# A change to a kernel

A Trainium2 kernel in raw Bass. Each change is traced through the code before it is run; then its result is given, and at the end why.

## The inputs

From the reference program:

~~~python
D_MODEL = 1024
BATCH = 1
SEQ = 256
DEPTH = 2
DEC_BATCH = 8
DEC_SEQ = 4
PAST_LEN = 2048
PAGE_SIZE = 128
N_BRANCH = 4
BRANCH_WIDTH = D_MODEL // N_BRANCH
EPS = 1e-6
GLA_HEADS = 4
GLA_HEAD_K = BRANCH_WIDTH // GLA_HEADS // 2
GLA_HEAD_V = BRANCH_WIDTH // GLA_HEADS
GLA_GATE_RANK = 16
GLA_GATE_TAU = 16.0
GLA_CHUNK = 32
MLA_HEADS = 4
MLA_NOPE_DIM = 64
MLA_ROPE_DIM = 32
MLA_V_DIM = BRANCH_WIDTH // MLA_HEADS
MLA_Q_LORA = 256
MLA_KV_LORA = 128
ROPE_THETA = 10000.0
Q_BLOCK = 128
RWKV_HEADS = 4
RWKV_HEAD = BRANCH_WIDTH // RWKV_HEADS
RWKV_DECAY_LORA = 64
RWKV_A_LORA = 64
RWKV_GATE_LORA = 128
RWKV_LN_EPS = 64e-5
MLSTM_HEADS = 4
MLSTM_HEAD_QK = BRANCH_WIDTH // MLSTM_HEADS
MLSTM_HEAD_V = BRANCH_WIDTH // MLSTM_HEADS
MLSTM_CHUNK = 64
MEM_LEN = 256
CA_HEADS = 4
CA_HEAD_DIM = D_MODEL // CA_HEADS
D_FF = 2816
CONV_W = 3
GLA_SIZES = (GLA_HEADS * GLA_HEAD_K, GLA_HEADS * GLA_HEAD_K, GLA_HEADS * GLA_HEAD_V, GLA_GATE_RANK, GLA_HEADS * GLA_HEAD_V)
~~~

The reference program's inputs, by name, type and shape:

~~~text
x_prompt: float32 [1, 256, 1024]
x_sample: float32 [8, 4, 1024]
mem_prompt: float32 [1, 256, 1024]
cache_ckv: float32 [2, 160, 128, 128]
cache_kpe: float32 [2, 160, 128, 32]
page_table: int32 [8, 16]
cache_mem_k: float32 [2, 8, 256, 4, 256]
cache_mem_v: float32 [2, 8, 256, 4, 256]
state_gla: float32 [2, 8, 4, 32, 64]
state_rwkv: float32 [2, 8, 4, 64, 64]
state_rwkv_shift: float32 [2, 8, 1024]
state_mlstm_c: float32 [2, 8, 4, 64, 64]
state_mlstm_n: float32 [2, 8, 4, 64]
state_mlstm_m: float32 [2, 8, 4]
state_conv: float32 [2, 8, 2, 2816]
norm_pre_mix: float32 [2, 1024]
norm_post_mix: float32 [2, 1024]
norm_pre_ca: float32 [2, 1024]
norm_post_ca: float32 [2, 1024]
norm_pre_ffn: float32 [2, 1024]
norm_post_ffn: float32 [2, 1024]
w_in: float32 [2, 1024, 7352]
gla_w_gate2: float32 [2, 16, 128]
gla_b_gate: float32 [2, 128]
gla_norm: float32 [2, 64]
mla_norm_q: float32 [2, 256]
mla_norm_kv: float32 [2, 128]
mla_w_uq: float32 [2, 256, 384]
mla_w_uk: float32 [2, 4, 128, 64]
mla_w_uv: float32 [2, 4, 128, 64]
rwkv_mu: float32 [2, 1024]
rwkv_w0: float32 [2, 256]
rwkv_w2: float32 [2, 64, 256]
rwkv_a0: float32 [2, 256]
rwkv_a2: float32 [2, 64, 256]
rwkv_g2: float32 [2, 128, 256]
rwkv_k_k: float32 [2, 256]
rwkv_k_a: float32 [2, 256]
rwkv_r_k: float32 [2, 4, 64]
rwkv_ln_w: float32 [2, 256]
rwkv_ln_b: float32 [2, 256]
mlstm_i_bias: float32 [2, 4]
mlstm_f_bias: float32 [2, 4]
mlstm_norm: float32 [2, 256]
w_branch: float32 [2, 4, 256, 1024]
w_out: float32 [2, 1024, 1024]
ca_norm_mem: float32 [2, 1024]
ca_w_q: float32 [2, 1024, 1024]
ca_w_k: float32 [2, 1024, 1024]
ca_w_v: float32 [2, 1024, 1024]
ca_w_o: float32 [2, 1024, 1024]
ffn_w_up: float32 [2, 1024, 5632]
ffn_conv_w: float32 [2, 3, 2816]
ffn_conv_b: float32 [2, 2816]
ffn_w_down: float32 [2, 2816, 1024]
~~~

## The kernel

This version passes the check below. Parts that the changes do not touch are left out, as marked.

~~~python
from contextlib import ExitStack
import numpy as np
import concourse.bass as bass
from concourse import mybir
F32 = mybir.dt.float32
I32 = mybir.dt.int32
ALU = mybir.AluOpType
ACT = mybir.ActivationFunctionType
AX = mybir.AxisListType
P = 128
D = 1024
KD = D // P
L = 2
TP, NB, TS = 256, 8, 4
NS = NB * TS
N = TP + NS
PAGES, PAGE = 16, 128
KV_SLOTS = 5
# ... lines 19 to 23 left out
CH = 64
NCH = TP // CH
TT = [(0, 128), (128, 128), (256, NS)]
# ... lines 27 to 44 left out
for _name, _n in (("gate2", 128), ("uq", 2 * 512), ("uk", 2 * 128), ("uv", 4 * 64), ("wa", 256), ("g2", 256)):
    MAT[_name] = _v
    _v += _n
NMAT = _v
# ... lines 49 to 55 stand in the diff
NCON = _v
SLOT = 16
RING = 5
ROW = 160
# ... lines 60 to 64 left out
def plan():
    tiles, at = [], 0
    def add(stage, index, n, reader, hold=False):
        nonlocal at
        tiles.append((stage, index, at, n, reader))
        if not hold:
            at += n
    for j in range(NF):
        add("in", j, KD, "act")
    at += (-at) % SLOT
    for i in range(3):
        add("in_tok", i, 4 * KD, "act", hold=i < 2)
    for stage, d, n in MIXING:
        add(stage, (d, n), *((KD, "act") if stage == "gate" else (2, "dve")))
    for j in range(KD):
        add("mem_k", j, KD, "act")
    for stage in ("mem_v0", "out", "mem_v1", "ca_q", "ca_o"):
        if stage in ("mem_v0", "mem_v1"):
            add(stage, 0, 4 * KD, "act", hold=True)
# ... lines 84 to 131 left out
PLACE = {stage: k * TIMES[series] for series, stages in STAGES.items() for k, stage in enumerate(stages)}
def program(nc, t_in, t_out):
    with ExitStack() as ctx:
# ... lines 135 to 137 left out
        def S(name):
            name = SERIES.get(name, name)
            if name not in sems:
                sems[name] = ctx.enter_context(nc.semaphore(name))
            return sems[name]
        def at(name, n=1):
            return S(name), n + PLACE.get(name, 0)
# ... lines 145 to 148 left out
        pages = sb("pages", [1, NB * PAGES], I32)
        X = sb("x_residual", [P, KD, N])
        H = sb("h_normed", [P, KD, N])
        O = sb("o_branches", [P, KD, N])
        SQ = sb("squares", [P, KD, N])
        PR = sb("projected", [P, RW, N])
        RE = sb("rwkv_projected", [P, 8, EXT])
# ... lines 156 to 162 stand in the diff
        def carve(word, *shape):
            n = int(np.prod(shape))
            assert word + n <= WORK, (word, n)
            a = work[:, word:word + n]
            if len(shape) == 2:
                a = a.rearrange("p (a b) -> p a b", a=shape[0])
            elif len(shape) == 3:
                a = a.rearrange("p (a b c) -> p a b c", a=shape[0], b=shape[1])
            return a, word + n
        def C(name, n=None, rows=P, r0=0):
            n = {"ident": P, "ones": P}.get(name, 1) if n is None else n
            return con[r0:r0 + rows, CON[name]:CON[name] + n]
# ... lines 175 to 178 left out
        ident = C("ident")
        eps, eps_r, one = C("eps"), C("eps_r"), C("one")
        kv, w0 = [], 0
        for i in range(KV_SLOTS - 1):
            a, w0 = carve(w0, PAGES, ROW)
            kv.append(a)
        lent = ring[:, LENT % RING:LENT % RING + 2, :].rearrange("p a b -> p (a b)")
        kv.append(lent[:, 0:PAGES * ROW].rearrange("p (g r) -> p g r", g=PAGES))
        g0 = w0
        g_t1, w0 = carve(g0, N)
        g_t2, w0 = carve(w0, N)
        g_t3, w0 = carve(w0, N)
        g_cum, w0 = carve(w0, N)
        g_eb, w0 = carve(w0, N)
        g_enb, w0 = carve(w0, N)
        g_ebe, w0 = carve(w0, N)
        g_q, w0 = carve(w0, N)
        g_k, w0 = carve(w0, N)
        g_ke, w0 = carve(w0, N)
        g_ktok, w0 = carve(w0, 3, P)
        g_att, w0 = carve(w0, 3, 512)
        sqf = SQ[:, :, :].rearrange("p a b -> p (a b)")
        g_vb = sqf[:, 0:4 * NB * 64].rearrange("p (h n) -> p h n", h=4)
        g_st, w0 = carve(w0, NCH + 1, 64)
        g_ra, w0 = carve(w0, 2, N)
        g_s0, w0 = carve(w0, NB, 64)
        g_s1, _ = carve(g0, NB, 64)
        m_cqn, w0 = carve(g0, 2, N)
        m_qn, w0 = carve(w0, 2, N)
        m_rr, w0 = carve(w0, 2, N)
        m_ta, w0 = carve(w0, N)
        m_tb, w0 = carve(w0, N)
        m_kt, _ = carve(g0, 4, 512)
        m_ck, w0 = carve(w0, N)
        m_cktok, w0 = carve(w0, 3, P)
# ... lines 214 to 221 stand in the diff
        m_p = [sqf[:, i * 1024:(i + 1) * 1024].rearrange("p (h s) -> p h s", h=4) for i in range(2)]
        m_pt, _ = carve(g0, 2, 4, P)
        m_mx, m_nm, m_sum, m_rec = ([sqf[:, 2048 + 8 * k + 4 * i:2052 + 8 * k + 4 * i] for i in range(2)] for k in range(4))
        m_ps = sqf[:, 0:512]
        m_pts = sqf[:, 512:1024].rearrange("p (i r) -> p i r", i=4)
# ... lines 227 to 237 stand in the diff
        l_x, l_t = O[:, 2, :], O[:, 3, :]
        l_fe, l_ie, l_me = (prf[:, k * EXT:(k + 1) * EXT] for k in range(3))
        l_nm = l_fe[:, 0:N]
# ... lines 241 to 244 left out
        l_g, w0 = carve(m_end, N)
        l_mo, w0 = carve(w0, 1 + NB)
        l_m0, w0 = carve(w0, NB)
        assert L_WORK + 8500 <= m_end
        w0 = L_WORK
        l_gw, w0 = carve(w0, 24)
        l_kw, w0 = carve(w0, 3, 256)
        l_w, w0 = carve(w0, 4, 416)
        l_vb, w0 = carve(w0, 4, NB * 64)
        l_c0, w0 = carve(w0, 2, NB * 64)
        l_n0, w0 = carve(w0, 2, NB)
        l_nbc, w0 = carve(w0, 2, NB, 64)
        l_so, w0 = carve(w0, 2, NB)
        l_qw, w0 = carve(w0, 2, NS)
        l_den, w0 = carve(w0, 2, N)
        l_h, w0 = carve(w0, 2, N)
        l_r, w0 = carve(w0, 2, N)
        l_cp, w0 = carve(w0, 2, 64)
        l_np, w0 = carve(w0, 2)
        r_tw, w0 = carve(0, N)
        r_sg, w0 = carve(w0, N)
        r_s, w0 = carve(w0, 2, N)
        r_a, w0 = carve(w0, 2, N)
        r_g, w0 = carve(w0, 2, N)
        r_kk, w0 = carve(w0, 2, N)
        r_t, w0 = carve(w0, 2, N)
        r_cs, w0 = carve(w0, 2, N)
        r_csx, w0 = carve(w0, 2, N)
        r_cse, w0 = carve(w0, 2, N)
        r_rk, w0 = carve(w0, 2, N)
        r_al, w0 = carve(w0, 2, N)
        r_be, w0 = carve(w0, 2, N)
        r_ka, w0 = carve(w0, 2, N)
        r_rh, w0 = carve(w0, 2, N)
        r_bo, w0 = carve(w0, 2, N)
        r_d = work[:, w0 - 5 * 2 * N:w0 - 5 * 2 * N + 8 * (EXT - 1)].rearrange("p (a b) -> p a b", a=8)
        r_tok, w0 = carve(w0, 4, 256)
        r_at, w0 = carve(w0, 4, P)
        r_tm, w0 = carve(w0, 4, P)
        r_tt, w0 = carve(w0, 4, P)
        r_x, w0 = carve(w0, 4, P)
        r_off, w0 = carve(w0, 4, P)
        r_bt, w0 = carve(w0, 4, P)
        r_rb, w0 = carve(w0, 4, P)
        r_rkm, w0 = carve(w0, 4, P)
        r_bv, w0 = carve(w0, 256)
        r_gt, w0 = carve(w0, 2, P)
        r_u, w0 = carve(w0, 256)
        r_st, w0 = carve(w0, 2, 64)
        r_s0, w0 = carve(w0, 2, NB * 64)
        r_ub = prf[:, 0:2048].rearrange("p (h n) -> p h n", h=4)
        r_vb = prf[:, 2048:4096].rearrange("p (h n) -> p h n", h=4)
        r_sh, w0 = carve(w0, 8, 1 + NB)
        r_tok2, w0 = carve(w0, 4, 256)
        r_bv2, w0 = carve(w0, 256)
        r_gt2, w0 = carve(w0, 2, P)
# ... lines 301 to 308 left out
        c_mem, w0 = carve(0, KD, MEM)
        c_mkt, w0 = carve(w0, KD, MEM)
        c_mv, w0 = carve(w0, 2, D)
# ... lines 312 to 316 left out
        c_pts, w0 = carve(w0, NB, 2, P)
        c_mx, w0 = carve(w0, 8)
        c_nm, w0 = carve(w0, 8)
        c_sum, w0 = carve(w0, 8)
        c_rec, w0 = carve(w0, 8)
# ... lines 322 to 325 left out
        f_f, w0 = carve(0, KF, N)
        f_a, w0 = carve(w0, 2, EXC)
        f_c, w0 = carve(w0, 2, EXC - 2)
        f_s, w0 = carve(w0, KF, 2 * NB)
        f_o, w0 = carve(w0, KF, 2 * (1 + NB))
        def per_batch(ap, n):
            return ap.rearrange("p (b t) -> p b t", t=n)
        def smp(ap):
            return per_batch(ap[:, TP:N], TS)
# ... lines 335 to 358 left out
        with nc.Block() as block:
            @block.sync
            def _(sp):
                sp.dma_start(con[:, :], t_in["const"]).then_inc(S("load_once"), 16)
                sp.dma_start(X[:, :, :], t_in["x"]).then_inc(S("load_once"), 16)
# ... lines 364 to 366 left out
            def _(act):
                act.wait_ge(S("load_once"), 48)
                for k in range(KD):
                    nc.scalar.activation(SQ[:, k, :], X[:, k, :], ACT.Square).then_inc(S("first_sq"), 1)
# ... lines 371 to 381 left out
        with nc.Fori(0, L) as layer:
# ... lines 383 to 392 left out
            with nc.Block() as block:
                @block.sync
                def _(sp):
# ... lines 396 to 400 left out
                    def cache(b):
                        at_b = [sp.value_load(pages[0:1, b * PAGES + p:b * PAGES + p + 1], min_val=0, max_val=POOL - 1)
                                for p in range(PAGES)]
                        if b >= KV_SLOTS:
                            sp.wait_ge(*at("mla_pv", b - KV_SLOTS + 1))
                        for p, page in enumerate(at_b):
                            src = t_in["pool"][bass.ds(layer, 1), bass.ds(page, 1)].rearrange("o g p a -> (o g p) a")
                            sp.dma_start(kv[b % KV_SLOTS][:, p, :], src).then_inc(S(f"kv_full{b % KV_SLOTS}"), 16)
# ... lines 409 to 417 left out
                    sp.wait_ge(*at("mla_pv", KV_SLOTS))
# ... lines 419 to 469 left out
                def _(pe):
                    mm = nc.tensor.matmul
                    def add(out, lhs, rhs):
                        return mm(out, lhs, rhs, start=False, stop=True, skip_group_check=True)
                    def put(out, lhs, rhs):
                        return mm(out, lhs, rhs, start=True, stop=True, skip_group_check=True)
                    def turn(out, in_):
                        k = in_.shape[0]
                        return nc.tensor.transpose(out, in_, ident[0:k, 0:k])
                    fences = [0]
                    def fence(ins):
                        fences[0] += 1
                        ins.then_inc(S("rows_free"), 1)
                        pe.wait_ge(*at("rows_free", fences[0]))
# ... lines 484 to 511 left out
                    def sum_squares(name, ks=range(KD), sq=SQ):
                        for k in ks:
                            pe.wait_ge(*at(name + "_sq", k + 1))
                            last = mm(ps[:, 7, 0:sq.shape[2]], C("ones"), sq[:, k, :], start=k == 0, stop=k == KD - 1)
# ... lines 516 to 528 left out
                        .then_inc(S("gla_z"), 1)
                    for g, t in tiles_of("in_tok"):
                        c0, n = TT[t[1]]
                        gemm(g, None, lhs=lambda k: H[:, k, c0:c0 + n])
# ... lines 533 to 546 stand in the diff
                        b0 = 64 * odd
                        for h in range(4):
                            r = slice(32 * h, 32 * h + 32)
                            for c in range(odd, NCH, 2):
                                last = put(ps[r, 4, c * 64:(c + 1) * 64], g_ktok[b0:b0 + 64, c // 2, r],
                                           VT[b0:b0 + 64, c // 2, h * 64:(h + 1) * 64])
                        if not odd:
                            fence(last)
                    for h in range(4):
                        r = slice(32 * h, 32 * h + 32)
                        last = put(ps[r, 5, :], g_ktok[0:NS, 2, r], g_vb[0:NS, h, :])
                    last.then_inc(S("gla_ds"), 1)
# ... lines 559 to 577 stand in the diff
                    for j in range(2):
                        last = put(ps[:, j, 0:N], C("blk64", P), SQ[:, j, :])
                    last.then_inc(S("gla_ss"), 1)
                    pe.wait_ge(*at("mla_sq"))
                    mm(ps[:, 2, 0:N], C("ones"), O[:, 5, :], start=True, stop=False)
                    mm(ps[:, 2, 0:N], C("ones"), O[:, 6, :], start=False, stop=True)
                    put(ps[:, 3, 0:N], C("ones"), O[:, 7, :]).then_inc(S("mla_ss"), 1)
                    pe.wait_ge(*at("mla_cq"))
                    for j in range(4):
                        for k in range(2):
                            last = mm(ps[:, 2 + j, 0:N], M("uq", k * 512 + j * P, k * 512 + (j + 1) * P), m_cqn[:, k, :],
# ... lines 589 to 591 left out
                    for i, (c0, n) in enumerate(TT):
                        last = turn(ps[0:n, 6, i * P:(i + 1) * P], m_ck[:, c0:c0 + n])
# ... lines 594 to 600 left out
                    for qt in range(2):
                        nk = (qt + 1) * P
                        q = slice(qt * P, (qt + 1) * P)
                        for h in (0, 2, 1, 3):
                            if h == 1:
                                fence(last)
                            r = slice(32 * h, 32 * h + 32)
                            out = ps[:, 2 * qt + h // 2, h % 2 * 256:h % 2 * 256 + nk]
                            put(out, m_ql[:, h, q], m_ck[:, 0:nk])
                            add(out, m_qp[r, q], m_kp[r, 0:nk])
                            last = add(out[:, q], ident, C("bias_tok", P))
                        last.then_inc(S("mla_s"), 1)
                    for qt in range(2):
                        pe.wait_ge(*at("mla_pn", qt + 1))
                        for b in range(qt + 1):
                            for h in range(4):
                                last = turn(ps[:, 4 + b, h * P:(h + 1) * P], m_p[qt][:, h, b * P:(b + 1) * P])
# ... lines 618 to 620 left out
                            pe.wait_ge(*at("mla_olc"))
                        for h in range(4):
                            for b in range(qt + 1):
                                last = mm(ps[:, 6, h * P:(h + 1) * P], m_cktok[:, b, :], m_pt[:, b, h, :],
# ... lines 625 to 638 stand in the diff
                            pe.wait_ge(*at("rotated_packed", b + 1))
                        if n >= 2:
                            pe.wait_ge(*at("pages_copied", n - 1))
                        for i in range(4):
# ... lines 643 to 655 stand in the diff
                        turn(ps[0:1, 7, 0:P], m_top[:, g:g + 1]).then_inc(S("mla_topt"), 1)
                    def maxima_back(g):
                        pe.wait_ge(*at("mla_max_s", g + 1))
                        turn(ps[:, 7, P:P + 1], m_row).then_inc(S("mla_maxt"), 1)
                    def attend(g):
                        pe.wait_ge(*at("mla_p_s", g + 1))
                        for i in range(4):
# ... lines 663 to 696 stand in the diff
                    maxima(g)
                    maxima_back(g)
                    attend(g)
                    outputs(g)
                    pe.wait_ge(*at("mla_ols", NB // 2))
# ... lines 702 to 707 left out
                    for i, (c0, n) in enumerate(TT):
                        turn(ps[0:n, 0, i * 8:i * 8 + 4], l_g[0:4, c0:c0 + n])
                        turn(ps[0:n, 0, i * 8 + 4:i * 8 + 8], l_rows[0:4, L_WE + c0:L_WE + c0 + n])
                    for hp in range(2):
                        sel = C("sel_p", 2 * P, 4)[:, hp * P:(hp + 1) * P]
# ... lines 713 to 715 left out
                    for i, (c0, n) in enumerate(TT):
                        for hp in range(2):
                            c = i % 2 * 256 + hp * P
                            last = turn(ps[0:n, 4 + i // 2, c:c + P], PR[:, MK + hp, c0:c0 + n])
# ... lines 720 to 791 left out
                    def rw_pairs(i):
                        c0, n = TT[i]
# ... lines 794 to 852 left out
                    for c in range(NCH):
# ... lines 854 to 859 left out
                        for h, r, hp in halves:
                            hc = slice(h * 64, (h + 1) * 64)
                            last = mm(ps[s, 0, hc], r_tt[i][s, h, s], r_bv[i][s, hc], start=h == 0, stop=c == 0,
                                      skip_group_check=True)
# ... lines 864 to 870 left out
                        tok = r_tok[i]
# ... lines 872 to 1018 left out
                def _(act):
                    step = Steps(act, "act_step")
                    A = nc.scalar.activation
                    def copy(out, in_, signal=None):
                        step(A(out, in_, ACT.Copy), signal)
                    def wait(name, n=1):
                        act.wait_ge(*at(name, n))
# ... lines 1026 to 1097 left out
                    def exps(g):
                        wait("mla_nm", g + 1)
                        step(A(m_ps, ps[:, g, :], ACT.Exp, bias=m_top[:, g:g + 1], scale=SCALE_MLA, accum_out=m_sums[:, 0:1]))
                        step(A(m_po, m_own[:, NS * g:NS * g + NS], ACT.Exp, bias=m_top[:, g:g + 1], scale=SCALE_MLA,
                               accum_out=m_sums[:, 1:2]), "mla_p_s")
# ... lines 1103 to 1105 left out
                    for b in range(NB):
                        if b == 3:
                            wait("ml_rows")
                            step(A(l_rows[0:4, :], l_rows[0:4, :], ACT.Exp), "ml_exp")
                        for j in range(5):
# ... lines 1111 to 1117 stand in the diff
                    exps(NB // 2 - 1)
                    wait("mla_o")
                    copy(O[:, 2:4, :], ps[:, 0:2, 0:N], "mla_done")
                    wait("ml_gw")
# ... lines 1122 to 1141 left out
                    step(A(r_t, r_t, ACT.Exp, bias=C("kk_b"), scale=-0.5), "rw_inv")
# ... lines 1143 to 1265 left out
                def _(dve):
                    step = Steps(dve, "dve_step")
                    v = nc.vector
                    def wait(name, n=1):
                        dve.wait_ge(*at(name, n))
                    def tt(out, a, b, op, signal=None):
                        step(v.tensor_tensor(out, a, b, op), signal)
                    def ts(out, a, s1, s2, op0, op1=None, signal=None):
                        if op1 is None:
                            step(v.tensor_scalar(out, a, s1, None, op0), signal)
                        else:
                            step(v.tensor_scalar(out, a, s1, s2, op0, op1), signal)
                    def stt(out, a, s, b, op0, op1, signal=None):
                        step(v.scalar_tensor_tensor(out, a, s, b, op0, op1), signal)
                    def copy(out, in_, signal=None):
                        step(v.tensor_copy(out, in_), signal)
                    def fill(out, value, signal=None):
                        step(v.memset(out, value), signal)
                    MUL, ADD, SUB, MAX, MIN = ALU.mult, ALU.add, ALU.subtract, ALU.max, ALU.min
# ... lines 1285 to 1289 left out
                    def residual(name):
                        wait(name + "_rstd")
                        step(v.reciprocal(RS[:, :], RS[:, :]))
                        for k in range(KD):
                            tt(O[:, k, :], O[:, k, :], RS[:, :], MUL)
                            tt(X[:, k, :], X[:, k, :], O[:, k, :], ADD, name + "_done")
                    wait("load_vec", 16)
                    step(v.reciprocal(RS, RS))
# ... lines 1298 to 1301 left out
                    fill(RE[:, :, 0:1], 0.0)
                    copy(RE[:, :, 1 + TP:EXT].rearrange("p a (b t) -> p a b t", t=1 + TS)[:, :, :, 0], r_hs[:, :, :], "halo")
                    wait("gla_z")
                    ts(g_t1, ps[:, 4, 0:N], V("gla_b"), None, ADD)
# ... lines 1306 to 1308 left out
                    step(v.tensor_tensor_scan(g_cum, C("reset", N), g_t2, 0.0, MUL, ADD))
                    tt(chunks(g_t2), bc(chunks(g_cum)[:, :, CH - 1:CH], [P, NCH, CH]), chunks(g_cum), SUB)
                    tt(smp(g_t2), bc(smp(g_cum)[:, :, TS - 1:TS], [P, NB, TS]), smp(g_cum), SUB, "gla_cum")
                    wait("gla_exp")
                    stt(g_q, PR[:, GQ, :], 32.0 ** -0.5, g_eb, MUL, MUL)
                    tt(g_k, PR[:, GK, :], g_enb, MUL)
                    tt(g_ke, PR[:, GK, :], g_ebe, MUL, "gla_k")
                    read_done(dve, "in_tok")
                    tt(g_vb.rearrange("p h (b v) -> p h b v", b=NB)[0:NS],
# ... lines 1318 to 1330 stand in the diff
                    copy(g_st[:, 1, :], ps[:, 4, 0:64])
                    for c in range(1, NCH):
                        e = (c + 1) * CH - 1
                        stt(g_st[:, c + 1, :], g_st[:, c, :], g_eb[:, e:e + 1], ps[:, 4, c * 64:(c + 1) * 64], MUL, ADD)
                    tt(g_s1, g_s0, bc(smp(g_eb)[:, :, TS - 1:TS], [P, NB, 64]), MUL)
# ... lines 1336 to 1343 left out
                    stt(m_ck, PR[:, CKV, :], V("norm_kv"), m_rr[:, 1, :], MUL, MUL)
                    tt(m_ta[0:32, :], PR[64:96, MIX1, :], C("cos", N, 32, 64), MUL)
                    tt(m_tb[0:32, :], PR[96:128, MIX1, :], C("sin", N, 32, 96), MUL)
                    tt(m_kp[0:32, :], m_ta[0:32, :], m_tb[0:32, :], ADD)
                    for r in (32, 64, 96):
                        copy(m_kp[r:r + 32, :], m_kp[0:32, :], "mla_norm" if r == 96 else None)
                    wait("mla_q")
                    copy(m_qn, ps[:, 2:4, 0:N])
                    tt(m_ta, ps[:, 4, 0:N], C("cos", N), MUL)
                    tt(m_tb, ps[:, 5, 0:N], C("sin", N), MUL)
# ... lines 1354 to 1370 stand in the diff
                        step(v.tensor_reduce(m_mx[qt].rearrange("p (a b) -> p a b", a=2),
                                             ps[:, 2 * qt:2 * qt + 2, :].rearrange("p a (b s) -> p a b s", b=2)[:, :, :, 0:nk],
                                             AX.X, MAX))
                        ts(m_nm[qt], m_mx[qt], -SCALE_MLA, None, MUL, signal="mla_max")
                    for qt in range(2):
                        nk = (qt + 1) * P
                        wait("mla_p", qt + 1)
                        step(v.reciprocal(m_rec[qt], m_sum[qt]))
                        p = m_p[qt][:, :, 0:nk]
                        tt(p, p, m_rec[qt].rearrange("p (h o) -> p h o", o=1).broadcast_to([P, 4, nk]), MUL, "mla_pn")
                    def pack_rotated(b):
                        wait(f"kv_full{b % KV_SLOTS}", 16 * PAGES * (b // KV_SLOTS + 1))
                        if b >= 2:
                            wait("pages_turned", 5 * (b - 2) + 1)
                        copy(m_kr[b % 2].rearrange("p (g r) -> p g r", r=32), kv[b % KV_SLOTS][:, :, P:ROW], "rotated_packed")
                    pack_rotated(0)
                    pack_rotated(1)
                    ts(l_x[0:4, :], PR[0:4, MIX2, :], V("f_bias", 0, 4), None, ADD)
                    stt(l_t[0:4, :], l_x[0:4, :], -1.0, l_x[0:4, :], MUL, MIN, "ml_abs")
# ... lines 1390 to 1396 stand in the diff
                    ts(ext_prompt(l_ie[0:4]), PR[0:4, MIX1, 0:TP], V("i_bias", 0, 4), None, ADD)
                    ts(ext_sample(l_ie[0:4]), smp(PR[0:4, MIX1, :]), V("i_bias", 0, 4), None, ADD)
                    wait("load_m0", 16)
# ... lines 1400 to 1403 left out
                    copy(ext_sample(l_fe[0:4]), smp(l_x[0:4]))
                    step(v.tensor_tensor_scan(l_me[0:4, :], l_fe[0:4, :], l_ie[0:4, :], 0.0, ADD, MAX))
                    step(v.tensor_tensor_scan(l_b[0:4, :], C("reset_m", N, 4), l_x[0:4, :], 0.0, MUL, ADD))
                    tt(l_nm[0:4, 0:TP], l_b[0:4, 0:TP], ext_prompt(l_me[0:4]), SUB)
                    tt(smp(l_nm[0:4]), smp(l_b[0:4]), ext_sample(l_me[0:4]), SUB)
                    tt(l_g[0:4, 0:TP], ext_prompt(l_ie[0:4]), l_b[0:4, 0:TP], SUB)
                    tt(smp(l_g[0:4]), ext_sample(l_ie[0:4]), smp(l_b[0:4]), SUB)
# ... lines 1411 to 1413 left out
                    tt(per_batch(rows[:, L_WI:L_WI + NS], TS), smp(l_nm[0:4]), bc(m0, [4, NB, TS]), ADD)
                    ts(rows[:, L_WE:L_WE + TP], l_g[0:4, 0:TP], l_nm[0:4, TP - 1:TP], None, ADD)
                    nm_end = smp(l_nm[0:4])[:, :, TS - 1:TS]
                    tt(per_batch(rows[:, L_WE + TP:L_WE + N], TS), smp(l_g[0:4]), bc(nm_end, [4, NB, TS]), ADD)
                    copy(l_mo[0:4, 0:1], l_me[0:4, TP:TP + 1])
# ... lines 1419 to 1432 stand in the diff
                        if g:
                            wait("mla_pv", 2 * g)
                        copy(m_pot, ps[0:NS, 7, 2 * P:3 * P])
                        copy(m_pts, ps[:, 6, :].rearrange("p (i r) -> p i r", i=4), "mla_pts")
# ... lines 1437 to 1450 stand in the diff
                    wait("ml_turned")
                    copy(l_gw[:, 0:16], ps[:, 0, 0:16])
                    copy(l_gw[0:NS, 16:24], ps[0:NS, 0, 16:24], "ml_gw")
                    for i, (c0, n) in enumerate(TT):
                        c = i % 2 * 256
                        tt(l_kw[0:n, i, :].rearrange("p (h k) -> p h k", h=4),
                           ps[0:n, 4 + i // 2, c:c + 256].rearrange("p (h k) -> p h k", h=4),
                           l_gw[0:n, i * 8 + 4:i * 8 + 8].rearrange("p (h o) -> p h o", o=1).broadcast_to([n, 4, 64]), MUL)
# ... lines 1459 to 1461 left out
                    tt(l_vb.rearrange("p h (b v) -> p h b v", b=NB)[0:NS],
                       VT[0:NS, 2, 256:512].rearrange("p (h o v) -> p h o v", h=4, o=1).broadcast_to([NS, 4, NB, 64]),
                       C("batch", NB, NS).rearrange("p (o b u) -> p o b u", o=1, u=1).broadcast_to([NS, 4, NB, 64]), MUL)
                    copy(l_nbc, l_n0.rearrange("p a (b o) -> p a b o", o=1).broadcast_to([P, 2, NB, 64]))
                    tt(r_d, RE[:, :, 0:EXT - 1], RE[:, :, 1:EXT], SUB)
                    for h in range(4):
# ... lines 1468 to 1471 left out
                        for j in (2 * h, 2 * h + 1):
                            stt(SQ[:, j, 0:TP], r_d[:, j, 0:TP], V("mu", j), ext_prompt(RE[:, j, :]), MUL, ADD)
                            stt(smp(SQ[:, j, :]), per_batch(r_d[:, j, TP:EXT - 1], 1 + TS)[:, :, 1:1 + TS], V("mu", j),
# ... lines 1475 to 1485 left out
                    for hp in range(2):
                        c0 = l_c0[:, hp, :].rearrange("p (b v) -> p b v", b=NB)
# ... lines 1488 to 1676 left out
        with nc.Block() as block:
            @block.sync
            def _(sp):
                sp.dma_start(t_out["y"], X[:, :, :]).then_inc(S("store_y"), 16)
# ... lines 1681 to 1687 left out
def constants():
    c = np.zeros((P, NCON), np.float32)
    def put(name, a):
        c[:a.shape[0], CON[name]:CON[name] + a.shape[1]] = a
    i = np.arange(P)
    row, col = i[:, None], i[None, :]
    put("ident", np.eye(P))
    put("ones", np.ones((P, P)))
    put("blk64", (row // 64 == col // 64) * 1.0)
    same, r4, c4 = row // CH == col // CH, row[:NS], col[:, :NS]
    put("upper", (same & (row <= col)) * 1.0)
    put("strict", (same & (row < col)) * 1.0)
# ... lines 1700 to 1702 left out
    for j in range(6):
        s = 1 << j
        later = (row // (2 * s) == col // (2 * s)) & (row // s % 2 == 0) & (col // s % 2 == 1)
        c[:, CON["level"] + j * P:CON["level"] + (j + 1) * P] = later
        if j == 0:
            put("level0", later.T * 1.0)
    put("bias_tok", np.where(col <= row, 0.0, NEG))
    m = np.zeros((P, 416))
# ... lines 1711 to 1721 stand in the diff
        at = CON["sel_p"] + h // 2 * P + h % 2 * 64
        c[h, at:at + 64] = 1
    put("batch", (np.arange(NS)[:, None] // TS == np.arange(NB)[None, :]) * 1.0)
    half = 16
    freq = (np.float32(10000.0) ** (-np.arange(half, dtype=np.float32) / np.float32(half))).astype(np.float32)
    pos = np.concatenate([np.arange(TP), PAGES * PAGE + np.arange(NS) % TS]).astype(np.float32)
    ang = (pos[None, :] * freq[:, None]).astype(np.float32).astype(np.float64)
    put("cos", np.tile(np.cos(ang), (8, 1)))
    put("sin", np.tile(np.concatenate([-np.sin(ang), np.sin(ang)]), (4, 1)))
    first = np.r_[np.arange(TP) % CH == 0, np.arange(NS) % TS == 0]
# ... lines 1732 to 1737 left out
def col(a, n):
# ... lines 1739 to 1745 left out
def stream(i, l):
# ... lines 1747 to 1754 left out
    tok = np.concatenate([w[:, 256:512], w[:, o_ml + 512:o_ml + 768]], 1)
# ... lines 1756 to 1771 left out
def kernel(**inputs):
# ... lines 1773 to 1839 left out
    tok = lambda t: t.transpose(0, 2, 1)
# ... lines 1841 to 1845 left out
    mm = tok(o["ml_m_ps"])
# ... lines 1847 to 1857 left out
~~~

## The check

Each version is built for the chip and then run in the instruction-level simulator with its race detector on. The run must end, and the outputs must be finite and agree with the reference within bounds. A version can fail by a data race, a semaphore race, a deadlock, NaN or inf, wrong values, a read of memory that it has not written, or a refusal by the build. The simulator fills memory that was never written with NaN and refuses most reads of bytes that still belong to an earlier tile. The race detector takes semaphore waits and drains, with what follows from them, as order. Queue order serves between TensorE's matmuls and transposes, except in the row-tile case below; on another engine it does not order a compute instruction's write after an earlier compute instruction's read, whatever the distance. It also counts as data races, when nothing orders them, two engines on one PSUM bank and 32-partition quadrant, reads included; two matmuls from different row tiles of one tiling mode into one bank and quadrant; and two Pool instructions in which different Q7 cores both read or both write the same 16 partitions, the cores being counted from each operand's start partition. A wait on an engine's compute instruction covers its earlier compute instructions. Most reads of SBUF or PSUM bytes last written under another tensor's name are refused, padding included.

## Change 1, to the kernel above

~~~diff
--- before.py
+++ after.py
@@ -49,7 +49,7 @@
 _v, CON = 0, {}
 for _name, _n in (("ident", 128), ("ones", 128), ("blk64", 128), ("upper", 128), ("strict", 128), ("upper_s", NS),
                   ("strict_s", NS), ("level", 6 * 128), ("level0", 128), ("bias_tok", 128), ("bias_m", 416),
-                  ("bias_own", 128), ("sum_own", 64), ("mem_own", NB), ("sel_h", 4 * 128), ("sel_p", 2 * 128), ("batch", NB), ("cos", N), ("sin", N),
+                  ("bias_own", 128), ("sum_own", 128), ("sel_own", 32), ("mem_own", NB), ("sel_h", 4 * 128), ("sel_p", 2 * 128), ("batch", NB), ("cos", N), ("sin", N),
                   ("reset", N), ("reset_m", N), ("eps", 1), ("eps_r", 1), ("one", 1), ("kk_b", 1)):
     CON[_name] = _v
     _v += _n
@@ -156,7 +156,7 @@
         VT = sb("values_by_token", [P, 3, 512])
         RS = sb("rstd", [P, N])[:, :]
         r_hs = sb("rwkv_last_rows", [P, 8, NB])
-        WORK = 17500
+        WORK = 17960
         L_WORK = 8640
         work = sb("work", [P, WORK])
         ps = ctx.enter_context(nc.psum_tensor("banks", [P, 8, 512], F32))
@@ -214,8 +214,8 @@
         m_kp, w0 = carve(w0, N)
         m_qp, w0 = carve(w0, N)
         m_ql, w0 = carve(w0, 4, N)
-        m_qz, w0 = carve(w0, 64 * NB + 48)
-        m_qpz, w0 = carve(w0, 64 * NB)
+        m_qz, w0 = carve(w0, NB // 2, 96)
+        m_qpz, w0 = carve(w0, NB // 2, 288)
         m_ol, w0 = carve(w0, 4, N)
         m_top, w0 = carve(w0, NB // 2)
         m_otop, m_end = carve(w0, NB // 2)
@@ -227,11 +227,12 @@
         m_own = sqf[:, 1024:1024 + P]
         m_po = sqf[:, 1152:1152 + NS]
         m_pot = sqf[0:NS, 1280:1280 + P]
-        m_os = sqf[0:64, 1408:1408 + P]
+        m_os = work[:, g0 + 2048:g0 + 2304]
+        m_selr = sqf[:, 1408:1440]
         m_row = sqf[0:1, 1536:1536 + P]
         m_tops = sqf[0:1, 1664:1664 + NS]
         m_sums = sqf[:, 1700:1702]
-        m_recs = sqf[0:64, 1702:1703]
+        m_recs = sqf[:, 1702:1703]
         m_krt = sqf[:, 1792:2304]
         m_kr = [O[:, :, :].rearrange("p a b -> p (a b)")[:, 4 * N + i * 512:4 * N + (i + 1) * 512] for i in range(2)]
         prf = PR[:, :, :].rearrange("p a b -> p (a b)")
@@ -533,14 +534,12 @@
                     read_done(pe, "in_tok")
                     pe.wait_ge(*at("gla_k"))
                     for i, (c0, n) in enumerate(TT):
-                        last = turn(ps[0:n, 3, i * P:(i + 1) * P], g_ke[:, c0:c0 + n])
+                        last = turn(ps[0:n, 7, i * P:(i + 1) * P], g_ke[:, c0:c0 + n])
                     last.then_inc(S("gla_turned"), 1)
-                    for h in range(4):
-                        r = slice(32 * h, 32 * h + 32)
-                        if h:
-                            fence(last)
-                        for i, (c0, n) in enumerate(TT):
-                            last = put(ps[0:n, i, h * n:(h + 1) * n], g_k[r, c0:c0 + n], g_q[r, c0:c0 + n])
+                    for i, (c0, n) in enumerate(TT):
+                        for h in range(4):
+                            r = slice(32 * h, 32 * h + 32)
+                            last = put(ps[0:n, h, c0:c0 + n], g_k[r, c0:c0 + n], g_q[r, c0:c0 + n])
                     last.then_inc(S("gla_att"), 1)
                     pe.wait_ge(*at("gla_kt"))
                     for odd in range(2):
@@ -559,19 +558,17 @@
                     pe.wait_ge(*at("gla_attm"))
                     pe.wait_ge(*at("gla_state"))
                     o_heads = [(h, slice(32 * h, 32 * h + 32), ps[64 * (h % 2):64 * (h % 2) + 64, 6 + h // 2, :]) for h in range(4)]
-                    for h, r, out in o_heads:
-                        for i, (c0, n) in enumerate(TT[:2]):
-                            last = put(out[:, c0:c0 + n], VT[0:n, i, h * 64:(h + 1) * 64], g_att[0:n, i, h * n:(h + 1) * n])
-                            for c in (2 * i, 2 * i + 1):
-                                if c:
-                                    last = add(out[:, c * CH:(c + 1) * CH], g_st[r, c, :], g_q[r, c * CH:(c + 1) * CH])
+                    for i, (c0, n) in enumerate(TT):
+                        for h, r, out in o_heads:
+                            last = mm(out[:, c0:c0 + n], VT[0:n, i, h * 64:(h + 1) * 64], g_att[0:n, i, h * n:(h + 1) * n],
+                                      start=i == 0, stop=True, skip_group_check=True)
                     fence(last)
-                    for h, r, out in o_heads:
-                        last = put(out[:, TP:N], VT[0:NS, 2, h * 64:(h + 1) * 64], g_att[0:NS, 2, h * NS:(h + 1) * NS])
-                    fence(last)
-                    for h, r, out in o_heads:
-                        for b in range(NB):
-                            j = TP + b * TS
+                    for c in range(1, NCH):
+                        for h, r, out in o_heads:
+                            last = add(out[:, c * CH:(c + 1) * CH], g_st[r, c, :], g_q[r, c * CH:(c + 1) * CH])
+                    for b in range(NB):
+                        j = TP + b * TS
+                        for h, r, out in o_heads:
                             last = add(out[:, j:j + TS], g_s0[r, b, :], g_q[r, j:j + TS])
                     last.then_inc(S("gla_o"), 1)
                     pe.wait_ge(*at("gla_sq"))
@@ -625,14 +622,14 @@
                                           start=b == 0, stop=b == qt)
                         last.then_inc(S("mla_ol"), 1)
                     pe.wait_ge(*at("mla_qs"))
-                    def q_rows(b, k):
-                        c = 64 * b + 48 - 16 * k
-                        return m_qz[:, c:c + 64]
+                    put(ps[:, 7, 0:P], ident, C("bias_own", P))
                     for b in range(NB):
-                        out = ps[64 * (b % 2):64 * (b % 2) + 64, 7, NS * (b // 2):NS * (b // 2) + NS]
-                        mm(out, q_rows(b, 0), m_ck[:, TP:N], start=b < 2, stop=False, skip_group_check=True)
-                        add(out, m_qpz[0:32, 64 * b:64 * b + 64], m_kp[0:32, TP:N])
-                    add(ps[:, 7, 0:P], ident, C("bias_own", P)).then_inc(S("mla_own"), 1)
+                        g, f = b // 2, b % 2
+                        add(ps[0:NS, 7, NS * g:NS * g + NS], m_qz[:, g, 32 * f:32 * f + 32], m_ck[:, TP:N])
+                    for b in range(NB):
+                        g, f = b // 2, b % 2
+                        last = add(ps[0:NS, 7, NS * g:NS * g + NS], m_qpz[0:32, g, P * f:P * f + 32], m_kp[0:32, TP:N])
+                    last.then_inc(S("mla_own"), 1)
                     def turns(b, j):
                         n = 5 * b + j
                         if j == 0:
@@ -643,13 +640,12 @@
                             src = kv[b % KV_SLOTS][:, 4 * i + j - 1, 0:P] if j else m_kr[b % 2][:, i * P:(i + 1) * P]
                             last = turn(ps[:, 4 + n % 2, i * P:(i + 1) * P], src)
                         last.then_inc(S("pages_turned"), 1)
-                    def scores(b, j):
-                        out = ps[64 * (b % 2):64 * (b % 2) + 64, b // 2, :]
-                        if j == 0:
-                            pe.wait_ge(*at("pages_copied", 5 * b + 1))
-                            mm(out, m_qpz[:, 64 * b:64 * b + 64], m_krt, start=True, stop=False)
-                        pe.wait_ge(*at("pages_copied", 5 * b + j + 2))
-                        last = mm(out, q_rows(b, j), m_kt[:, j, :], start=False, stop=j == 3)
+                    def scores(b):
+                        g, f = b // 2, b % 2
+                        pe.wait_ge(*at("pages_copied", 5 * b + 5))
+                        mm(ps[:, g, :], m_qpz[:, g, P * f:P * f + P], m_krt, start=f == 0, stop=True, skip_group_check=True)
+                        for j in range(4):
+                            last = add(ps[32 * j:32 * j + 32, g, :], m_qz[:, g, 32 * f:32 * f + 32], m_kt[:, j, :])
                         last.then_inc(S("page_scores"), 1)
                     def maxima(g):
                         pe.wait_ge(*at("mla_top", g + 1))
@@ -663,34 +659,39 @@
                             turn(ps[:, 6, i * P:(i + 1) * P], m_ps[:, i * P:(i + 1) * P])
                         turn(ps[0:NS, 7, 2 * P:3 * P], m_po).then_inc(S("mla_pt_s"), 1)
                         pe.wait_ge(*at("mla_pts", g + 1))
-                        put(ps[0:64, 7, 384:385], C("sum_own", 64), m_sums[:, 0:1])
-                        add(ps[0:64, 7, 384:385], C("sum_own", 64), m_sums[:, 1:2])
+                        put(ps[:, 7, 384:385], C("sum_own", P), m_sums[:, 0:1])
+                        add(ps[:, 7, 384:385], C("sum_own", P), m_sums[:, 1:2])
                         for b in (2 * g, 2 * g + 1):
-                            f = b % 2
-                            out = ps[32 * f:32 * f + 16, 7, P:2 * P]
-                            for p in range(PAGES):
-                                r = 64 * f + 16 * (p % 4)
-                                mm(out, m_pts[:, p // 4, r:r + 16], kv[b % KV_SLOTS][:, p, 0:P], start=p == 0, stop=False)
-                            last = mm(out, m_pot[:, 64 * f:64 * f + 16], m_cktok[0:NS, 2, :], start=False, stop=True)
+                            c = P + P * (b % 2)
+                            for i in range(4):
+                                for j in range(4):
+                                    r = slice(32 * j, 32 * j + 32)
+                                    mm(ps[r, 7, c:c + P], m_pts[:, i, r], kv[b % KV_SLOTS][:, 4 * i + j, 0:P],
+                                       start=i == 0 and b % 2 == 0, stop=True, skip_group_check=True)
+                            last = add(ps[0:NS, 7, c:c + P], m_pot[:, 0:NS], m_cktok[0:NS, 2, :])
                             last.then_inc(S("mla_pv"), 1)
                     def outputs(g):
                         pe.wait_ge(*at("mla_os", g + 1))
-                        turn(ps[:, 7, 0:64], m_os).then_inc(S("mla_ot"), 1)
+                        for f in range(2):
+                            last = put(ps[:, 7, 16 * f:16 * f + 16], m_os[:, P * f:P * f + P], m_selr[:, 16 * f:16 * f + 16])
+                        last.then_inc(S("mla_ot"), 1)
+                    turns(0, 0)
+                    turns(0, 1)
                     for b in range(NB):
                         g = b // 2 - 1
-                        turns(b, 0)
-                        turns(b, 1)
-                        for j in range(4):
-                            if j < 3:
-                                turns(b, j + 2)
-                            scores(b, j)
-                            if b % 2 == 0 and g >= 0:
-                                if j == 0:
-                                    maxima(g)
-                                if j == 1:
-                                    maxima_back(g)
-                            elif b % 2 and g >= 0 and j == 0:
-                                outputs(g)
+                        turns(b, 2)
+                        if b % 2 == 0 and g >= 0:
+                            maxima(g)
+                        elif g >= 0:
+                            outputs(g)
+                        turns(b, 3)
+                        if b % 2 == 0 and g >= 0:
+                            maxima_back(g)
+                        turns(b, 4)
+                        if b + 1 < NB:
+                            turns(b + 1, 0)
+                            turns(b + 1, 1)
+                        scores(b)
                         if b % 2 == 0 and g >= 0:
                             attend(g)
                     g = NB // 2 - 1
@@ -1111,7 +1112,7 @@
                             n = 5 * b + j
                             wait("pages_turned", n + 1)
                             if b:
-                                wait("page_scores", 4 * (b - 1) + max(j, 1))
+                                wait("page_scores", b)
                             copy(m_kt[:, j - 1, :] if j else m_krt, ps[:, 4 + n % 2, :], "pages_copied")
                         if b % 2 == 0 and b:
                             exps(b // 2 - 1)
@@ -1318,13 +1319,13 @@
                        VT[0:NS, 2, 0:256].rearrange("p (h o v) -> p h o v", h=4, o=1).broadcast_to([NS, 4, NB, 64]),
                        C("batch", NB, NS).rearrange("p (o b u) -> p o b u", o=1, u=1).broadcast_to([NS, 4, NB, 64]), MUL)
                     wait("gla_turned")
-                    copy(g_ktok[:, 0:2, :], ps[:, 3, 0:2 * P].rearrange("p (a b) -> p a b", a=2))
-                    copy(g_ktok[0:NS, 2, :], ps[0:NS, 3, 2 * P:3 * P], "gla_kt")
+                    copy(g_ktok[:, 0:2, :], ps[:, 7, 0:2 * P].rearrange("p (a b) -> p a b", a=2))
+                    copy(g_ktok[0:NS, 2, :], ps[0:NS, 7, 2 * P:3 * P], "gla_kt")
                     wait("gla_att")
                     for i, (c0, n) in enumerate(TT):
                         m = C("upper", P) if i < 2 else C("upper_s", NS, NS)
                         tt(g_att[0:n, i, 0:4 * n].rearrange("p (h t) -> p h t", h=4),
-                           ps[0:n, i, 0:4 * n].rearrange("p (h t) -> p h t", h=4),
+                           ps[0:n, 0:4, c0:c0 + n],
                            m.rearrange("p (o t) -> p o t", o=1).broadcast_to([n, 4, n]), MUL, "gla_attm" if i == 2 else None)
                     wait("gla_ds")
                     wait("load_gla", 16)
@@ -1354,17 +1355,19 @@
                     tt(m_qp, m_ta, m_tb, ADD)
                     copy(m_cktok[:, 0:2, :], ps[:, 6, 0:2 * P].rearrange("p (a b) -> p a b", a=2))
                     copy(m_cktok[0:NS, 2, :], ps[0:NS, 6, 2 * P:3 * P], "mla_qn")
-                    qpz = m_qpz.rearrange("p (b k q) -> p b k q", b=NB, k=4)
+                    qpz = m_qpz.rearrange("p g (f z) -> p g f z", f=2)
+                    qz = m_qz.rearrange("p g (f z) -> p g f z", f=2)
+                    def pairs(ap):
+                        return ap[:, TP:N].rearrange("p (g f t) -> p g f t", f=2, t=TS)
                     fill(m_qz, 0.0)
                     fill(m_qpz, 0.0)
                     for h in range(4):
-                        copy(qpz[0:32, :, 0, TS * h:TS * h + TS], smp(m_qp)[32 * h:32 * h + 32])
+                        copy(qpz[0:32, :, :, TS * h:TS * h + TS], pairs(m_qp[32 * h:32 * h + 32]))
                     for k in range(1, 4):
-                        copy(qpz[32 * k:32 * k + 32, :, k, :], qpz[0:32, :, 0, :])
+                        copy(qpz[32 * k:32 * k + 32, :, :, 32 * k:32 * k + 16], qpz[0:32, :, :, 0:16])
                     wait("mla_qlc")
                     for h in range(4):
-                        copy(m_qz[:, 0:64 * NB].rearrange("p (b z) -> p b z", b=NB)[:, :, 48 + TS * h:48 + TS * h + TS],
-                             smp(m_ql[:, h, :]), "mla_qs" if h == 3 else None)
+                        copy(qz[:, :, :, TS * h:TS * h + TS], pairs(m_ql[:, h, :]), "mla_qs" if h == 3 else None)
                     for qt in range(2):
                         nk = (qt + 1) * P
                         wait("mla_s", qt + 1)
@@ -1390,7 +1393,6 @@
                     wait("mla_own")
                     copy(m_own, ps[:, 7, 0:P])
                     step(v.tensor_reduce(m_otop, ps[:, 7, 0:P].rearrange("p (g k) -> p g k", k=NS), AX.X, MAX), "mla_own_max")
-                    fill(m_os, 0.0)
                     pack_rotated(2)
                     fill(l_fe[0:4, :], NEG)
                     fill(l_ie[0:4, :], 0.0)
@@ -1419,14 +1421,13 @@
                     copy(l_mo[0:4, 1:1 + NB].rearrange("p (b o) -> p b o", o=1), ext_sample(l_me[0:4])[:, :, TS - 1:TS])
                     tt(rows[:, L_SO:L_SO + NB].rearrange("p (b o) -> p b o", o=1), m0, nm_end, ADD, "ml_rows")
                     for g in range(NB // 2):
-                        wait("page_scores", 8 * g + 8)
+                        wait("page_scores", 2 * g + 2)
                         step(v.tensor_reduce(m_top[:, g:g + 1], ps[:, g, :], AX.X, MAX))
                         tt(m_top[:, g:g + 1], m_top[:, g:g + 1], m_otop[:, g:g + 1], MAX, "mla_top")
                         wait("mla_topt", g + 1)
-                        step(v.tensor_reduce(m_tops.rearrange("p (f q) -> p f q", f=2),
-                                             ps[0:1, 7, 0:P].rearrange("p (f k q) -> p f q k", f=2, k=4), AX.X, MAX))
-                        copy(m_row.rearrange("p (f k q) -> p f k q", f=2, k=4),
-                             m_tops.rearrange("p (f o q) -> p f o q", f=2, o=1).broadcast_to([1, 2, 4, 16]), "mla_max_s")
+                        step(v.tensor_reduce(m_tops, ps[0:1, 7, 0:P].rearrange("p (k q) -> p q k", k=4), AX.X, MAX))
+                        copy(m_row.rearrange("p (k q) -> p k q", k=4),
+                             m_tops.rearrange("p (o q) -> p o q", o=1).broadcast_to([1, 4, 32]), "mla_max_s")
                         wait("mla_maxt", g + 1)
                         ts(m_top[:, g:g + 1], ps[:, 7, P:P + 1], -SCALE_MLA, None, MUL, signal="mla_nm")
                         wait("mla_pt_s", g + 1)
@@ -1437,14 +1438,13 @@
                         if 2 * g + 3 < NB:
                             pack_rotated(2 * g + 3)
                         wait("mla_pv", 2 * g + 2)
-                        step(v.reciprocal(m_recs, ps[0:64, 7, 384:385]))
-                        ts(m_os[0:16], ps[0:16, 7, P:2 * P], m_recs[0:16], None, MUL)
-                        ts(m_os[32:48], ps[32:48, 7, P:2 * P], m_recs[32:48], None, MUL, signal="mla_os")
+                        step(v.reciprocal(m_recs, ps[:, 7, 384:385]))
+                        ts(m_selr, C("sel_own", 32), m_recs, None, MUL)
+                        copy(m_os, ps[:, 7, P:3 * P], "mla_os")
                         wait("mla_ot", g + 1)
                         j = TP + 2 * TS * g
                         copy(m_ol[:, :, j:j + 2 * TS].rearrange("p h (f t) -> p h f t", f=2),
-                             ps[:, 7, 0:64].rearrange("p (f r) -> p f r", f=2)[:, :, 0:16].rearrange("p f (h t) -> p h f t", h=4),
-                             "mla_ols")
+                             ps[:, 7, 0:32].rearrange("p (f h t) -> p h f t", f=2, h=4), "mla_ols")
                         if 2 * g + 4 < NB:
                             pack_rotated(2 * g + 4)
                     wait("mla_done")
@@ -1711,11 +1711,11 @@
     m[:, 0:128] = m[:, 256:384] = np.where(row <= col, 0.0, NEG)
     m[:NS, 384:416] = np.where(same4 & (r4 <= c4), 0.0, NEG)
     put("bias_m", m)
-    half, part, tok = row // 64, row // 16 % 4, row % TS
+    part, half, tok = row // 32, row // 16 % 2, row % TS
     group, key = np.arange(P)[None, :] // NS, np.arange(P)[None, :] % NS
     put("bias_own", np.where((part == 0) & (key // TS == 2 * group + half) & (key % TS <= tok), 0.0, NEG))
-    col = np.arange(64)[None, :]
-    put("sum_own", ((half == col // 32) & (row % 16 == col % 16)) * 1.0)
+    put("sum_own", (row % 32 == np.arange(P)[None, :] % 32) * 1.0)
+    put("sel_own", (row % 32 == np.arange(32)[None, :]) * 1.0)
     put("mem_own", (row % NS // TS == np.arange(NB)[None, :]) * 1.0)
     for h in range(4):
         c[h, CON["sel_h"] + h * P:CON["sel_h"] + (h + 1) * P] = 1
~~~

### Trace

1. The diff in order.
 - Constants: `sum_own` goes from 64 to 128 columns and `sel_own` (32) is new.
 - `WORK` goes from 17500 to 17960.
 - `m_qz` becomes [4, 96] and `m_qpz` [4, 288]. `m_os` moves to `work`, `m_selr` is new, `m_recs` gets 128 rows.
 - GLA: the `g_ke` turns move to bank 7, attention goes to banks 0-3 with one head each, and three fences are gone. The output matmuls in banks 6 and 7 are reordered with one fence.
 - MLA sample own scores: bank 7, 32 rows, bias put first.
 - `scores(b)` is one call per batch, so `page_scores` counts 1 per batch.
 - `attend` and `outputs` use 32-row column tiles and a selecting matmul.
 - The PE loop has a new order: `turns(b + 1, 0)` and `turns(b + 1, 1)` come before `scores(b)`.
 - ACT waits `page_scores` at b.
 - DVE gets new copies, maxima and normalisation. `fill(m_os, 0.0)` is gone.
 - `constants()` fills the new tables.

2. Space in `work`. `g0` = 4·16·160 = 10240. The m_ carve runs 10816, 11392, 11968, 12256, 12544, 12832, 13216, 13504, 13792, 14944, then `m_qz` to 15328, `m_qpz` to 16480, `m_ol` to 17632 and `m_end` 17640. `l_g`, `l_mo` and `l_m0` end at 17945, below 17960. The assert 8640 + 8500 = 17140 <= 17640 holds. The SBUF total grows by 1840 + 384 bytes; the sizes of `RW` and the vectors are left out, so it cannot be formed.

3. GLA attention. Does dropping the fences let different row tiles meet in one bank? `put(ps[0:n, h, c0:c0 + n], g_k[r, ...], g_q[r, ...])` sends row tile h to bank h only. Each `start=True` clears bits and leaves data, so the three column ranges of a bank survive. DVE reads `ps[0:n, 0:4, c0:c0 + n]` after `gla_att`, and PE meanwhile writes banks 4 and 5. No conflict.

4. GLA output. With i = 0 the start clears bank 6 or 7 on the head's two quadrants. i = 1 and i = 2 find clear bits and overwrite, as the Trainium skill's PSUM page states for a matmul without `first_mm`. i = 2 has K = 32 on row tile 0. The later adds use row tile h, and `fence(last)` stands between. After it, each bank and quadrant sees one row tile. The `gla_kt` wait precedes the reuse of bank 7. This closes.

5. Query layout. `qz` splits 96 into f=2, z=48, so data stands in columns 0..15 and 48..63. Slice 0:32 gives output rows 0..15, and slice 32:64 gives rows 16..31. `qpz` splits 288 into z=144: f = 0 fills 32k..32k+15, f = 1 fills 144+32k.., and slice 128:256 sees those at 16+32k. The last, k = 3, ends at 256. Both `fill` calls cover the zeros.

6. Own scores. The bias put sets bits over bank 7, columns 0:128, and the adds to `ps[0:NS, 7, ...]` accumulate. `bias_own` with part = row // 32 and half = row // 16 % 2 matches rows 0..15 for even b and 16..31 for odd b. Rows 32 and up stay NEG and give exp 0.

7. `scores`. For f = 0 the 128-row matmul starts bank g. For f = 1 it adds, with zeros on the other batch's rows. The adds `ps[32 * j:32 * j + 32, g, :]` match pages 4i + j, and the block-diagonal `m_qpz` matches the `m_krt` partitions. The values are consistent.

8. `m_os` at words 12288..12544 lies past `m_kt` (10240..12288) and over `m_tb`, whose last read is DVE's `tt(m_qp, m_ta, m_tb, ADD)`. It is fully written by `copy(m_os, ps[:, 7, P:3 * P], "mla_os")` before PE reads it, so the removed fill is not needed.

9. Turn and copy pipeline. `turns` waits `pages_copied` n - 1, and ACT waits `page_scores` b. At b = 0, PE does n = 0..4, then n = 5 (needs 4 copies) and n = 6 (needs 5). `scores(0)` needs 5 copies, and none of those waits for a score. Copy n = 5 needs `page_scores` 1, already on its way. At b = 1, n = 7 needs 6 copies, which follow `scores(0)`. That chain alone does not lock.

10. The other wait in `turns`: for j == 0, `pe.wait_ge(*at("rotated_packed", b + 1))`. Can each pack come early enough now that `turns(b + 1, 0)` is pulled ahead? DVE issues `pack_rotated(0)`, `(1)` and `(2)` before its g loop, so the count reaches 3. b = 0 calls `turns(1, 0)`, needing 2. b = 1 calls `turns(2, 0)`, needing 3. Both are met.

11. Iteration b = 2, g = 0 on PE: `turns(2, 2)`, `maxima(0)`, `turns(2, 3)`, `maxima_back(0)`, `turns(2, 4)`, then `turns(3, 0)`, which waits for `rotated_packed` 4. Only after it come `turns(3, 1)`, `scores(2)` and `attend(0)`.

12. The fourth pack is `pack_rotated(2 * g + 3)` at g = 0. In DVE order, before it stand `wait("mla_topt", g + 1)`, `wait("mla_maxt", g + 1)`, the `mla_nm` signal, `wait("mla_pt_s", g + 1)` and the `mla_pts` copy. The first two are served by `maxima(0)` and `maxima_back(0)`. The third needs `mla_pt_s` at 1, incremented only by `turn(ps[0:NS, 7, 2 * P:3 * P], m_po).then_inc(S("mla_pt_s"), 1)` inside `attend(0)`. PE reaches `attend(0)` only after `turns(3, 0)`.

13. Could another signal lift `rotated_packed` to 4? Each pack makes one signal, and its index 3 is printed in the g loop, behind that wait. Before the change `turns(3, 0)` opened iteration b = 3, after `attend(0)`, so the order held. Now PE waits for DVE's pack 3 while DVE waits for PE's `attend(0)`. ACT can finish copy n = 14 and `exps(0)`, but it increments neither semaphore. The cycle is closed in the first layer.

14. Weighing. Layout, bits, fences and sums close. The SBUF total stays open but is only a possibility. The circular wait of steps 11-13 rests on printed lines and holds on every schedule. The forecast is that the run stops in iteration b = 2 of the page loop with PE on `rotated_packed` and DVE on `mla_pt_s`.

Verdict before the run: it deadlocks (chance of passing: 3 in 100).

### Result

The version deadlocked.

~~~text
DeadlockException: Deadlock detected!
simulate(): machine quiescent with 7 timeline(s) still parked — deadlock:
  Core 0: PE waits for DVE, DVE waits for PE.
  The program has branches, so an instruction said to be still to come may never run.
  Core 0: PE is stuck at I-3406 (EventSemaphore, just before kernel.py:479): rotated_packed (Sem155) is 3 and must be >= 4. DVE I-7616 (TensorCopy, kernel.py:1282) adds 1 on each pass of its loop, and DVE is stuck in that loop at I-7692; 7 more instructions would add to it.
  Core 0: DVE is stuck at I-7692 (TensorCopy, kernel.py:1282): mla_pt_s (Sem164) is 0 and must be >= 1. PE I-3427 (Matmult, kernel.py:479) would add 1, but comes 18 instructions after I-3406, where PE is stuck; 3 more instructions would add to it.
  Core 0: SP is stuck at I-9380 (FusedRegOps, just before kernel.py:409): mla_pv (Sem115) is 0 and must be >= 1. PE I-3447 (Matmult, kernel.py:474) would add 1, but comes 37 instructions after I-3406, where PE is stuck; 7 more instructions would add to it.
  Core 0: ACT is stuck at I-6456 (EventSemaphore, just before kernel.py:1024): pages_turned (Sem156) is 15 and must be >= 16. PE I-3317 (Matmult, kernel.py:479) adds 1 on each pass of its loop, and PE is stuck in that loop at I-3406; 39 more instructions would add to it.
  Core 0: PL is stuck at I-2738 (EventSemaphore, just before kernel.py:359): mla_scalar (Sem124) is 3 and must be >= 4. ACT I-6335 (Activation, kernel.py:1073) adds 1 on each pass of its loop, and ACT is stuck in that loop at I-6456; 3 more instructions would add to it.
~~~

## Why change 1 failed

Another version passed the same check. Against the failing version:

~~~diff
--- before.py
+++ after.py
@@ -1430,13 +1430,13 @@
                              m_tops.rearrange("p (o q) -> p o q", o=1).broadcast_to([1, 4, 32]), "mla_max_s")
                         wait("mla_maxt", g + 1)
                         ts(m_top[:, g:g + 1], ps[:, 7, P:P + 1], -SCALE_MLA, None, MUL, signal="mla_nm")
+                        if 2 * g + 3 < NB:
+                            pack_rotated(2 * g + 3)
                         wait("mla_pt_s", g + 1)
                         if g:
                             wait("mla_pv", 2 * g)
                         copy(m_pot, ps[0:NS, 7, 2 * P:3 * P])
                         copy(m_pts, ps[:, 6, :].rearrange("p (i r) -> p i r", i=4), "mla_pts")
-                        if 2 * g + 3 < NB:
-                            pack_rotated(2 * g + 3)
                         wait("mla_pv", 2 * g + 2)
                         step(v.reciprocal(m_recs, ps[:, 7, 384:385]))
                         ts(m_selr, C("sel_own", 32), m_recs, None, MUL)
~~~

The deciding rule comes from the code. A blocking wait holds back everything behind it on its queue, and here two such waits depend on each other.

Change 1 moves `turns(b + 1, 0)` ahead of `scores(b)` and `attend(g)`. At b = 2, PE meets `turns(3, 0)`, whose wait on `rotated_packed` asks for 3 + 1 = 4. DVE has issued packs 0, 1 and 2, so the count is 3. The fourth is `pack_rotated(2 * g + 3)` at g = 0, which stands behind `wait("mla_pt_s", g + 1)`. That semaphore rises only in `attend(0)`, which PE issues after `turns(3, 0)`. The message names both ends: PE at I-3406 with 3 of 4, DVE at I-7692 with 0 of 1. SP, ACT and PL are parked behind them; `pages_turned` 15 equals turns n = 0 to 14.

In the kernel before the change, `turns(b, 0)` opened iteration b = 3, after `attend(0)` of b = 2, which protected the same DVE order.

The repair moves the two lines of pack 2g + 3 ahead of the `mla_pt_s` wait. Pack 3 itself then waits only for its page loads, which do not wait for `mla_pv` since 3 < 5, and for `pages_turned` 6, long reached; the `mla_topt` and `mla_maxt` waits still ahead of it are served by `maxima(0)` and `maxima_back(0)`, which PE issues before `turns(3, 0)`. This removes the cycle rather than hiding it. A chip would hang too: its engines would block on the same waits (not run).

The trace in hindsight. The forecast was right, and for the reported cause. Steps 11 to 13 decided it: pack 3 behind `mla_pt_s`, `attend(0)` behind `turns(3, 0)`. Their side claim also holds, since ACT is parked at `pages_turned` 16, past copy n = 14 and `exps(0)`. The recount confirms 17640 for `m_end`, 17945 for the `l_m0` end, and growth of 1840 + 384 bytes. Step 2 left the SBUF total open because of left-out sizes; the build produced a program that ran, so space was no obstacle. The value and layout checks of steps 3 to 8 are not settled by the failing run, which stopped earlier; the passing version keeps that code and passed.

To carry over. When a software pipeline pulls the next iteration's step ahead of the current one's consumer, list every semaphore that step waits on, and check that the producing engine signals it before its own wait on that consumer, for both even and odd iterations.
